# A change to a kernel

A Trainium2 kernel in raw Bass. Each change is traced through the code before it is run; then its result is given, and at the end why.

## The inputs

From the reference program:

~~~python
D_MODEL = 1024
BATCH = 1
SEQ = 1024
DEPTH = 2
DEC_BATCH = 8
DEC_SEQ = 4
PAST_LEN = 8192
PAGE_SIZE = 128
N_MIXERS = 2
BRANCH = D_MODEL
HEAD_DIM = 128
N_HEADS = BRANCH // HEAD_DIM
HEAD_DK = HEAD_DIM
HEAD_DV = HEAD_DIM
CONV_W = 3
HGRN_CHUNK = 64
N_CONV_LAYERS = (DEPTH + 1) // 2
N_HGRN_LAYERS = DEPTH // 2
RMS_EPS = 1e-6
LOG_F_FLOOR = -20.0
kernel_name = "hybrid_shortconv_hgrn2_decode_step"
_drawn_inputs = setup_inputs
def setup_inputs(seed: int = 0) -> dict:
    key = jax.random.key(seed)
    ks = jax.random.split(key, 11)
    E = BRANCH
    return {
        "x_prompt": jax.random.normal(ks[0], (BATCH, SEQ, D_MODEL), jnp.float32),
        "x_sample": jax.random.normal(ks[1], (DEC_BATCH, DEC_SEQ, D_MODEL), jnp.float32),
        "state_conv": jax.random.normal(ks[2], (N_CONV_LAYERS, DEC_BATCH, CONV_W - 1, E), jnp.float32),
        "state_hgrn": 0.5 * jax.random.normal(ks[3], (N_HGRN_LAYERS, DEC_BATCH, N_HEADS, HEAD_DK, HEAD_DV), jnp.float32),
        "norm_pre": 1.0 + 0.05 * jax.random.normal(ks[4], (DEPTH, D_MODEL), jnp.float32),
        "w_in": jax.random.normal(ks[5], (DEPTH, D_MODEL, 4 * E), jnp.float32) * D_MODEL ** -0.5,
        "conv_w": jax.random.normal(ks[6], (N_CONV_LAYERS, CONV_W, E), jnp.float32) * CONV_W ** -0.5,
        "hgrn_lb_logits": 0.5 * jax.random.normal(ks[7], (N_HGRN_LAYERS, E), jnp.float32),
        "hgrn_onorm": 1.0 + 0.05 * jax.random.normal(ks[8], (N_HGRN_LAYERS, HEAD_DV), jnp.float32),
        "w_out": jax.random.normal(ks[9], (DEPTH, E, D_MODEL), jnp.float32) * E ** -0.5,
        "norm_post": 1.0 + 0.05 * jax.random.normal(ks[10], (DEPTH, D_MODEL), jnp.float32),
    }
def setup_inputs(seed=0):
    import zlib
    import numpy as np
    out = dict(_drawn_inputs(seed))
    spreads = {}
    factors = {}
    for name, (base, spread) in spreads.items():
        noise = np.random.default_rng([zlib.crc32(name.encode()), seed]).standard_normal(out[name].shape)
        drawn = base * np.exp(spread * noise) if base else spread * noise
        out[name] = __import__('jax').numpy.asarray(drawn.astype(out[name].dtype))
    for name, factor in factors.items():
        out[name] = (out[name] * factor).astype(out[name].dtype)
    return out
~~~

## The kernel

This version passes the check below. Parts that the changes do not touch are left out, as marked.

~~~python
from contextlib import ExitStack
import concourse.bass as bass
from concourse import mybir
F32 = mybir.dt.float32
F32R = mybir.dt.float32r
U8 = mybir.dt.uint8
ALU = mybir.AluOpType
ACT = mybir.ActivationFunctionType
AX = mybir.AxisListType
P = 128
D = 1024
KT = D // P
NP = 1024
NB, NS = 8, 4
NSAMP = NB * NS
T = NP + NSAMP
CH = T // 3
NCH = 3
CK = NP // P
EPS = 1e-6
F_FLOOR = 2.061153622438558e-09
QSCALE = float(P) ** -0.5
B4 = 4
LEVELS = (4, 8, 16, 32, 64)
MASKED = (4, 8, 16)
TT = CK + 1
HALF = D // 2
ORDER2 = (4, 0, 5, 1, 6, 2, 8, 3, 7)
PARTS = 4
class Events:
    def __init__(self, sem, names):
        self.sem, self.names = sem, list(names)
        self.index = {n: k for k, n in enumerate(self.names)}
        self.cursor = 0
    def now(self, name):
        assert self.names[self.cursor % len(self.names)] == name, (name, self.names[self.cursor % len(self.names)])
        self.cursor += 1
        return self.sem
    def at(self, round_, name):
        return round_ * len(self.names) + self.index[name] + 1
def build(nc, x_prompt, x_sample, state_conv, state_hgrn, norm_pre, w_in, conv_w, lb_logits, onorm,
          w_out, norm_post, y_prompt, y_sample, conv_p, conv_s, hgrn_p, hgrn_s):
    ctx = ExitStack()
    with ctx:
        def sb(name, shape, dt=F32):
            return ctx.enter_context(nc.sbuf_tensor(name, shape, dt))
        def sem(name):
            return ctx.enter_context(nc.semaphore(name))
        REG = 2 * KT * T
        reg_a = sb("reg_a", [P, REG], F32R)
        reg_b = sb("reg_b", [P, REG], F32R)
        wsplit = sb("wsplit", [P, 2, 2, KT, P], F32R)
        wraw = sb("wraw", [P, 2, KT, P])
        def halves(reg):
            return [reg[:, i * KT * T:(i + 1) * KT * T].rearrange("p (k t) -> p k t", k=KT) for i in range(2)]
        def wout_tile(reg, m):
            if m < 2:
                return [wsplit[:, m, i].rearrange("p k c -> p (k c)") for i in range(2)]
            at = 2 * (m - 2) * D
            return [reg[:, at + i * D:at + (i + 1) * D] for i in range(2)]
        ident = sb("ident", [P, P])
        cst = sb("cst", [P, 65])
        PRE, POST, CW, LBL, ONRM = 0, 2 * KT, 4 * KT, 7 * KT, 8 * KT
# ... lines 64 to 69 left out
        ARENA = 11744
# ... lines 71 to 73 left out
            def __init__(self, at=0):
                self.at = at
            def take(self, n):
                self.at += n
                assert self.at <= ARENA, self.at
                return arena[:, self.at - n:self.at]
# ... lines 80 to 93 left out
        UL = 2 + NP
# ... lines 95 to 111 left out
        STK = 3 * NSAMP
# ... lines 113 to 119 left out
        def rows_at(at):
            return arena[:, at:at + D]
        o_x = [rows_at(i * D) for i in range(3)]
        o_n = [rows_at((3 + i) * D) for i in range(2)]
        o_t = rows_at(5 * D + 224 + T)
        o_g = rows_at(8 * T + 64)
        o_tr = [rows_at(8 * T + 64 + (1 + i) * D) for i in range(2)]
        assert 8 * T + 64 + 3 * D <= ARENA
        def o_part(i, half):
            rows = (wraw[:, 0].rearrange("p k c -> p (k c)"), wraw[:, 1].rearrange("p k c -> p (k c)"), r_q, r_vr)[i]
            return rows[:, half * HALF:(half + 1) * HALF]
        bank = [ctx.enter_context(nc.psum_tensor(f"bank{i}", [P, 512], F32)) for i in range(8)]
        x1_dram = nc.dram_tensor("x1_scratch", (T, D), F32, kind="Internal").ap()
# ... lines 133 to 140 left out
        S_AN = Events(sem("start_act_norm"), ["sq", "sd"])
        S_AT = Events(sem("start_act_split"), ["hi"])
        S_DN = Events(sem("start_dve_norm"), ["rs", "xn"])
        S_DT = Events(sem("start_dve_split"), ["ta", "tb"])
        S_LO = Events(sem("start_dve_lo"), ["lo"])
        S_PE = Events(sem("start_pe"), ["ta", "tb"])
        eps_set = sem("eps_set")
        K_PE, K_DVE, K_ACT = sem("const_pe"), sem("const_dve"), sem("const_act")
        C_ACT = Events(sem("conv_act"), ["g0", "g1", "g2", "h0", "h1", "h2"])
        C_DVE = Events(sem("conv_dve"), ["st", "cw", "a0", "a1", "a2", "last", "o0", "o1", "o2", "l0", "l1", "l2"])
        tail_pe, tail_act = sem("state_pe"), sem("state_act")
        y_done, w_used, part_done, part_moved = sem("y_done"), sem("w_out_used"), sem("part_done"), sem("part_moved")
        A_PO = Events(sem("out_act"), ["s0", "s1", "sd1", "sq", "sd2"])
        V_PO = Events(sem("out_dve"), ["ms", "rs", "t0", "t1", "x1", "rs2", "xn"])
        P_TR = Events(sem("turn_pe"), ["ta", "tb"])
        V_TR = Events(sem("turn_dve"), ["ga", "gb", "lo"])
        A_TR = Events(sem("turn_act"), ["hi"])
        A_P2 = Events(sem("out2_act"), ["s0", "s1", "sd1"])
        V_P2 = Events(sem("out2_dve"), ["ms", "rs", "t0", "t1", "x"])
        V_Y = Events(sem("out2_sum"), ["y0", "y1"])
        q_sig, z_sig = sem("q_sig"), sem("z_sig")
        PR = Events(sem("rec_pe"), ["vt", "dg", "L4", "kst", "L8", "os", "L16", "us", "L32", "L64",
                                    "kt", "u", "o0", "o1"])
        VR = Events(sem("rec_dve"), ["lb", "v3", "qc", "k", "fa", "f", "tt", "rf", "rt", "q0", "q2", "q3", "k0", "k2", "k3",
                                     "vl", "vs", "am", "as", "w2", "u2", "qb", "k3c", "kl", "w4", "c4", "u4", "w8", "c8", "u8", "w16", "c16", "u16", "w32", "c32", "u32", "ss",
                                     "sn0", "snew", "w64", "c64", "u64"]
                    + [f"s{c}" for c in range(CK)] + ["r0", "r1", "rs", "rss", "on0", "on1", "ons"])
        AR = Events(sem("rec_act"), ["vh", "vt", "kts", "os", "sqs", "kt", "sq0", "sq1", "sd", "sds"])
# ... lines 169 to 173 left out
        stored = [sem(f"rows_stored{i}") for i in range(3)]
        cout = sem("conv_out")
        NW1, NW2, NW3 = 4 * KT, 5 * KT, 9 * KT
        G_IN2, G_OUT2 = 3 * NW1, 6 * NW1
        def wsrc(w, col):
            return w[:, bass.ds(col, P)].rearrange("(k p) c -> p k c", p=P)
        def emptied(n):
            return n + 1
        def bank_use(n):
            return n - KT
        MID = 6.5
        SPLIT_OUT = {4: (1, 2), 5: (3,), 6: (4,), 7: (5,), 8: (6, 7)}
        def rows_of(i):
            return P if i < CK else NSAMP
        FIRST = ((0, 0), (0, 1), (1, 0), (1, 1), (0, 2), (1, 2), (2, 0), (2, 1), (2, 2))
        block = ctx.enter_context(nc.Block())
        @block.sync
        def _(sp):
            def load_w(n, src, slot, half, guard=True):
                if guard:
                    sp.wait_ge(w_lo, n - 1)
                sp.dma_start(wraw[:, slot], src).then_inc(w_in_s[slot], 16)
            def load_input(i):
                r = rows_of(i)
                src = x_prompt[0, i * P:(i + 1) * P, :] if i < 8 else x_sample.rearrange("b s d -> (b s) d")
                sp.dma_start(st_x[i % 3][0:r, :], src).then_inc(x_in[i % 3], 16)
# ... lines 200 to 204 left out
            for i in range(9):
                if i >= 3:
                    sp.wait_ge(S_DN.sem, S_DN.at(i - 3, "xn"))
                if i:
                    load_input(i)
# ... lines 210 to 218 left out
            def wrows(w, k):
                return w[k * P:(k + 1) * P, :].rearrange("p (k c) -> p k c", k=KT)
            def x_rows(i, out):
                p, s = (y_prompt, y_sample) if out else (x_prompt, x_sample)
                return p[0, i * P:(i + 1) * P, :] if i < CK else s.rearrange("b s d -> (b s) d")
            def load_x(i):
                if i >= 3:
                    sp.wait_ge(V_PO.sem, V_PO.at(i - 3, "xn"))
                    sp.wait_ge(stored[i % 3], 16 * (i // 3))
                sp.dma_start(o_x[i % 3][0:rows_of(i), :], x_rows(i, False)).then_inc(xr_in[i % 3], 16)
            for k in range(KT):
                load_w(NW1 + k, wrows(w_out[0], k), k % 2, None)
# ... lines 231 to 236 left out
            sp.wait_ge(cout, 32)
            sp.dma_start(o_g, norm_post[0:1, :].broadcast_to([P, D])).then_inc(g_in, 16)
            QC, FC, VC, ZC = 0, D, 2 * D, 3 * D
            for i in range(TT):
                if i == 0:
# ... lines 242 to 244 left out
                    load_w(NW2 + 1, wsrc(w_in[1], QC), 1, None)
                sp.wait_ge(V_PO.sem, V_PO.at(i, "x1"))
                sp.dma_start(x1_dram[i * P:i * P + rows_of(i), :], o_x[i % 3][0:rows_of(i), :]).then_inc(stored[i % 3], 16)
                if i + 3 < TT:
                    load_x(i + 3)
# ... lines 250 to 256 left out
            for i in range(3):
                sp.wait_ge(stored[i], 48)
            sp.wait_ge(s0_out, KT * 16)
            sp.wait_ge(sp_out, KT * 16)
            sp.wait_ge(o_lo, KT)
            def load_x1(n):
                i = ORDER2[n]
                if n >= 3:
                    sp.wait_ge(stored[n % 3], 48 + 16 * (n // 3))
                sp.dma_start(o_x[n % 3][0:rows_of(i), :], x1_dram[i * P:i * P + rows_of(i), :]).then_inc(xr_in[n % 3], 16)
            load_x1(0)
            sp.dma_start(o_g, norm_post[1:2, :].broadcast_to([P, D])).then_inc(g_in, 16)
            load_x1(1)
            load_x1(2)
            for n in range(TT):
                i = ORDER2[n]
                sp.wait_ge(V_P2.sem, V_P2.at(n, "x"))
                sp.dma_start(x_rows(i, True), o_x[n % 3][0:rows_of(i), :]).then_inc(stored[n % 3], 16)
                if n + 3 < TT:
                    load_x1(n + 3)
            sp.wait_ge(cout, 32)
            for i in range(3):
                sp.wait_ge(stored[i], 96)
        @block.gpsimd
        def _(pool):
            pool.memset(ident[:, :], 0.0).then_inc(pool_ev.now("id0"), 1)
            pool.wait_ge(pool_ev.sem, pool_ev.at(0, "id0"))
            pool.affine_select(out=ident[:, :], in_=ident[:, :], compare_op=ALU.not_equal, fill=1.0, base=0,
                               pattern=[[-1, P]], channel_multiplier=1).then_inc(pool_ev.now("id"), 1)
            for i, m in enumerate(MASKED):
                scr = st_ms[:, 64 * i:64 * i + 64]
                v = scr.rearrange("p (b r) -> p b r", r=m)
                nb = 64 // m
                pool.memset(scr, 1.0).then_inc(pool_ev.now(f"m{m}a"), 1)
                pool.wait_ge(pool_ev.sem, pool_ev.at(0, f"m{m}a"))
                pool.affine_select(out=v, in_=v, compare_op=ALU.is_ge, fill=0.0, base=0,
                                   pattern=[[-2 * m, nb], [0, m]], channel_multiplier=1).then_inc(pool_ev.now(f"m{m}b"), 1)
                pool.wait_ge(pool_ev.sem, pool_ev.at(0, f"m{m}b"))
                pool.affine_select(out=v, in_=v, compare_op=ALU.is_ge, fill=0.0, base=m - 1,
                                   pattern=[[2 * m, nb], [0, m]], channel_multiplier=-1).then_inc(pool_ev.now(f"m{m}c"), 1)
            for g in range(3):
                own = bmask[g * NSAMP:(g + 1) * NSAMP, :]
                pool.memset(own, 1.0).then_inc(pool_ev.now(f"b{g}a"), 1)
                pool.wait_ge(pool_ev.sem, pool_ev.at(0, f"b{g}a"))
                pool.affine_select(out=own, in_=own, compare_op=ALU.is_ge, fill=0.0, base=0,
                                   pattern=[[-NS, NB]], channel_multiplier=1).then_inc(pool_ev.now(f"b{g}b"), 1)
                pool.wait_ge(pool_ev.sem, pool_ev.at(0, f"b{g}b"))
                pool.affine_select(out=own, in_=own, compare_op=ALU.is_ge, fill=0.0, base=NS - 1,
                                   pattern=[[NS, NB]], channel_multiplier=-1).then_inc(pool_ev.now(f"b{g}c"), 1)
            pool.wait_ge(pool_ev.sem, pool_ev.at(0, "b2c"))
            pool.memset(mask4[:, :], 1.0).then_inc(pool_ev.now("d0"), 1)
            pool.wait_ge(pool_ev.sem, pool_ev.at(0, "d0"))
            v = mask4[:, :].rearrange("p (b r) -> p b r", r=B4)
            pool.affine_select(out=v, in_=v, compare_op=ALU.is_ge, fill=0.0, base=0,
                               pattern=[[-B4, P // B4], [0, B4]], channel_multiplier=1).then_inc(pool_ev.now("d1"), 1)
            pool.wait_ge(pool_ev.sem, pool_ev.at(0, "d1"))
            pool.affine_select(out=v, in_=v, compare_op=ALU.is_ge, fill=0.0, base=0,
                               pattern=[[B4, P // B4], [1, B4]], channel_multiplier=-1).then_inc(pool_ev.now("d2"), 1)
            pool.memset(r_qb[:, :], 0.0).then_inc(pool_ev.now("qb0"), 1)
            def spread_v(h):
                pool.wait_ge(VR.sem, VR.at(h, "vs"))
                pool.tensor_tensor(kv_stk[0:STK, 0:NB * P].rearrange("p (b v) -> p b v", b=NB),
                                   v_stk[0:STK, :].bitcast(F32).unsqueeze(1).broadcast_to([STK, NB, P]),
                                   bmask[0:STK, :].unsqueeze(2).broadcast_to([STK, NB, P]),
                                   ALU.mult).then_inc(pool_rec, 1)
            spread_v(0)
            with pool.Fori(1, KT) as h:
                spread_v(h)
        @block.tensor
        def _(pe):
# ... lines 327 to 338 left out
            def turn_input(i):
                r = rows_of(i)
                pe.wait_ge(S_DN.sem, S_DN.at(i, "xn"))
                if i >= 2:
                    pe.wait_ge(S_DT.sem, S_DT.at(i - 2, "tb"))
                for half in range(2):
                    for k in range(4):
                        kk = half * 4 + k
                        mm = nc.tensor.transpose(bank[pairs[i % 2][half]][:, k * P:k * P + r],
                                                 st_n[i % 2][0:r, kk * P:(kk + 1) * P], ident[0:r, 0:r])
                    mm.then_inc(S_PE.now("ta" if half == 0 else "tb"), 1)
            def group(b, w, src, c, use, mid=None):
                pe.wait_ge(bank_free[b], emptied(use))
                for k in range(KT):
                    if mid and k == KT // 2:
                        mid()
                    rhs = [s[:, k, c * CH:(c + 1) * CH] for s in src]
                    for i, (wi, hi) in enumerate(((0, 0), (1, 0), (0, 1))):
                        mm = nc.tensor.matmul(bank[b][:, 0:CH], w[wi][:, k, :], rhs[hi],
                                              start=(k == 0 and i == 0), stop=(k == KT - 1 and i == 2))
                mm.then_inc(proj_done, 1)
            def slot(i):
                return [wsplit[:, i, 0], wsplit[:, i, 1]]
            h0, o0 = halves(reg_a), halves(reg_b)
            START = {4: (0, 0), 5: (1, 0), 7: (0, 1), 8: (1, 1)}
# ... lines 364 to 373 left out
            def conv_tiles(j, tiles):
                for t in tiles:
                    pe.wait_ge(w_lo, j * 4 + t + 1)
                    for c in range(NCH):
                        group(c, slot(t % 2), h0, c, j * 4 + t)
# ... lines 379 to 382 left out
            for half in range(2):
# ... lines 384 to 387 left out
                mm.then_inc(tail_pe, 1)
            def products(k, halves_, w, src, i, start, stop):
                r = rows_of(i)
                for side, terms in ((0, (0, 1)), (1, (0,))):
                    for b, half in halves_:
                        for wi in terms:
                            mm = nc.tensor.matmul(bank[b][0:r, :], src[side][:, k, i * P:i * P + r],
                                                  w[wi][:, half * HALF:(half + 1) * HALF],
                                                  start=(start and side == 0 and wi == 0), stop=(stop and side == 1))
                return mm
            def turn_rows(i):
                r = rows_of(i)
                pe.wait_ge(V_PO.sem, V_PO.at(i, "xn"))
                if i:
                    pe.wait_ge(V_TR.sem, V_TR.at(i - 1, "gb"))
                for half, name in enumerate(("ta", "tb")):
                    for k in range(4):
                        kk = half * 4 + k
                        mm = nc.tensor.transpose(bank[6 + half][:, k * P:k * P + r],
                                                 o_n[i % 2][0:r, kk * P:(kk + 1) * P], ident[0:r, 0:r])
                    mm.then_inc(P_TR.now(name), 1)
# ... lines 409 to 416 left out
                    for i in range(3):
                        products(k, ((2 * i, 0), (2 * i + 1, 1)), wout_tile(reg_a, k), o0, i, k == 0, False)
            for i in range(3):
                for k in (KT - 2, KT - 1):
                    mm = products(k, ((2 * i, 0), (2 * i + 1, 1)), wout_tile(reg_a, k), o0, i, False, k == KT - 1)
                mm.then_inc(y_done, 1)
            TURN = {(3, 3): 0, (4, 3): 1, (4, 7): 2, (5, 7): 3, (6, 3): 4, (6, 7): 5, (7, 7): 6}
            for i in range(3, TT):
                pe.wait_ge(V_PO.sem, V_PO.at(i - 3, "t1"))
                for k in range(KT):
                    b = 2 * (i % 3)
                    mm = products(k, ((b, 0), (b + 1, 1)), wout_tile(reg_a, k), o0, i, k == 0, k == KT - 1)
                    if k == KT - 1:
                        mm.then_inc(y_done, 1)
                    elif i == TT - 1 and k < 2:
                        mm.then_inc(w_used, 1)
                    if (i, k) in TURN:
                        turn_rows(TURN[i, k])
            h1, o1 = halves(reg_b), halves(reg_a)
            def tokens(c, n=P):
                return slice(c * P, c * P + n)
# ... lines 438 to 450 left out
            def turn_output(h):
                pe.wait_ge(VR.sem, VR.at(h, "ons"))
                for c in range(CK):
                    nc.tensor.transpose(bank[5 + c // 4][:, tokens(c % 4)], r_kt[:, tokens(c)], ident[:, :])
                nc.tensor.transpose(bank[7][:, 256:256 + NSAMP], r_kt[0:NSAMP, CK * P:],
                                    ident[0:NSAMP, 0:NSAMP]).then_inc(ot_done, 1)
            def rec(h, s, last):
# ... lines 458 to 469 left out
                elif s == 3:
# ... lines 471 to 474 left out
                    nc.tensor.matmul(bank[7][0:NSAMP, 0:NSAMP], r_K[:, NP:], r_Q[:, NP:], start=True,
                                     stop=True).then_inc(PR.now("dg"), 1)
                elif s == 4:
                    pe.wait_ge(VR.sem, VR.at(h, "w2"))
# ... lines 479 to 527 left out
            def tile(n, s, use):
                pe.wait_ge(w_lo, n + 1)
                for c in range(NCH):
                    yield lambda c=c, mid=None: group(c, slot(s), h1, c, use, mid)
            for n, (i, c) in enumerate(FIRST):
                pe.wait_ge(w_lo, NW2 + i + 1)
                if i == 0:
                    pe.wait_ge(V_TR.sem, V_TR.at((2, 5, 8)[c], "lo"))
                    pe.wait_ge(V_PO.sem, V_PO.at((6, 6, 7)[c], "t1"))
                group(c, slot(i % 2), h1, c, bank_use(NW2 + i))
                if n < 2:
                    turn_rows(TT - 2 + n)
            def iteration(j, last):
                base = NW2 - 1 + 4 * j
                for t in range(4):
                    runs = list(tile(base + t, (1 + t) % 2, bank_use(base + t)))
                    for c in range(NCH):
                        runs[c](mid=(lambda: rec(j - 1, MID, last)) if 3 * t + c == 7 else None)
                        rec(j - 1, 3 * t + c, last)
            iteration(1, None)
            with pe.Fori(2, KT) as j:
                iteration(j, j - 2)
            def part(n, ks):
                if ks[0] == 0:
                    if n >= NCH:
                        pe.wait_ge(part_moved, n - 2)
                    else:
                        pe.wait_ge(bank_free[n], emptied(bank_use(NW3)))
                for k in ks:
                    mm = products(k, ((n % 3, n % 2),), wout_tile(reg_b, k), o1, n // 2, k == 0, k == KT - 2)
                if ks[-1] == KT - 2:
                    mm.then_inc(part_done, 1)
            def first_parts(*ks):
                for k in ks:
                    pe.wait_ge(w_lo, NW3 + k + 1)
                    if k == 0:
                        pe.wait_ge(o_lo, KT - 1)
                    for n in range(NCH):
                        part(n, (k,))
            others = tuple(range(KT - 1))
            FILL = {4: (0,), 5: (1,), 6: (2, 3), 7: (4,), 8: (5, 6)}
            FILL2 = {9: (3,), 10: (4, 5), 11: (6, 7)}
            runs = list(tile(NW3 - 1, 1, bank_use(NW3 - 1)))
            for s in range(12):
# ... lines 572 to 579 left out
                for n in FILL2.get(s, ()):
                    part(n, others)
            pe.wait_ge(part_moved, 2 * PARTS - 1)
            turn_output(KT - 1)
            pe.wait_ge(part_moved, 2 * PARTS)
            for n, i in enumerate(ORDER2):
                b = 2 * (n % 4)
                where = ((b, 0), (b + 1, 1))
                if n >= 4:
                    pe.wait_ge(V_P2.sem, V_P2.at(n - 4, "t1"))
                elif n == 1:
                    pe.wait_ge(o_rdy, KT)
                if i >= PARTS:
                    for k in range(KT - 1):
                        products(k, where, wout_tile(reg_b, k), o1, i, k == 0, False)
                if n == 0:
                    pe.wait_ge(o_lo, KT)
                    pe.wait_ge(w_lo, NW3 + KT)
                products(KT - 1, where, wout_tile(reg_b, KT - 1), o1, i, i < PARTS, True).then_inc(y_done, 1)
        @block.scalar
        def _(act):
            A = nc.scalar.activation
            def split_hi(s, half, used, dst=None):
                act.wait_ge(w_in_s[s], half * 16)
                act.wait_ge(proj_done, used)
                A(wsplit[:, s, 0] if dst is None else dst, wraw[:, s], ACT.Copy).then_inc(w_hi, 1)
            def normalise(i):
                r = P if i < 8 else NSAMP
                act.wait_ge(x_in[i % 3], 16 * (i // 3 + 1))
                if i:
                    act.wait_ge(S_AN.sem, S_AN.at(i - 1, "sq"))
                A(st_scr[0:r, :], st_x[i % 3][0:r, :], ACT.Square,
                  accum_out=small[0:r, i:i + 1]).then_inc(S_AN.now("sq"), 1)
                act.wait_ge(S_AN.sem, S_AN.at(i, "sq"))
                A(small[0:r, 16 + i:17 + i], small[0:r, i:i + 1], ACT.Sqrt, bias=eps[0:r, :],
                  scale=1.0 / D).then_inc(S_AN.now("sd"), 1)
            def move_v(c):
                act.wait_ge(proj_done, 2 * c + 1)
                A(c_v[:, c * CH:(c + 1) * CH], bank[c][:, 0:CH], ACT.Copy).then_inc(bank_free[c], 1)
# ... lines 619 to 635 left out
            act.wait_ge(S_LO.sem, S_LO.at(8, "lo"))
            def conv_tiles(j, first=False):
                for t in range(1 if first else 0, 4):
                    n3 = 12 * j + 3 * t
# ... lines 640 to 655 left out
            for half in range(2):
                act.wait_ge(tail_pe, 2)
                A(c_last18[0:18, half * 512:(half + 1) * 512], bank[6 + half][0:18, :], ACT.Copy).then_inc(tail_act, 1)
            def square(src, dst, ev, name, col, r):
                A(dst[0:r, :], src, ACT.Square, accum_out=small[0:r, col:col + 1]).then_inc(ev.now(name), 1)
            def col(n, what):
                return 8 * (n % 2) + ("a", "b", "ms", "sd", "rs", "ms2", "sd2", "rs2").index(what)
            def root(n, src, dst, r, scale=1.0 / D):
                return A(small[0:r, col(n, dst):col(n, dst) + 1], small[0:r, col(n, src):col(n, src) + 1], ACT.Sqrt,
                         bias=eps[0:r, :], scale=scale)
            def squares_y(i):
                r = rows_of(i)
                if i >= 2:
                    act.wait_ge(P_TR.sem, P_TR.at(i - 2, "tb"))
                act.wait_ge(y_done, i + 1)
                for half in range(2):
                    square(bank[2 * (i % 3) + half][0:r, :], o_n[i % 2][:, half * HALF:(half + 1) * HALF], A_PO,
                           f"s{half}", col(i, "ab"[half]), r)
            def turned_hi(i):
                r = rows_of(i)
                act.wait_ge(V_TR.sem, V_TR.at(i, "gb"))
                A(halves(reg_b)[0][:, :, i * P:i * P + r], o_tr[i % 2].rearrange("p (k t) -> p k t", k=KT)[:, :, 0:r],
                  ACT.Copy).then_inc(A_TR.now("hi"), 1)
# ... lines 679 to 701 left out
                act.wait_ge(V_PO.sem, V_PO.at(i, "ms"))
# ... lines 703 to 707 left out
                act.wait_ge(V_PO.sem, V_PO.at(i, "x1"))
# ... lines 709 to 718 left out
            def turn_hi(h):
                act.wait_ge(o_rdy, h + 1)
                A(reg_a[:, bass.ds(h * T, T)], r_o, ACT.Copy).then_inc(o_hi, 1)
            states = r_s.rearrange("p (b v) -> p b v", b=NB)
            def rec(h, s, last):
                if s == 1:
                    if last is None:
                        act.wait_ge(V_TR.sem, V_TR.at(TT - 1, "lo"))
                    else:
                        act.wait_ge(sp_out, h * 16)
# ... lines 729 to 754 left out
                elif s == 10:
                    act.wait_ge(PR.sem, PR.at(h, "o1"))
                    for half in range(2):
                        A(r_sq[:, half * 512:(half + 1) * 512], bank[3 + half][:, :], ACT.Square).then_inc(AR.now(f"sq{half}"), 1)
# ... lines 759 to 765 left out
            for n, (i, c) in enumerate(FIRST):
                if n == 6:
                    for k in range(3):
                        act.wait_ge(stored[k], 48)
                    act.wait_ge(V_TR.sem, V_TR.at(TT - 1, "lo"))
                if n:
                    evac("vqf"[i], c, G_IN2 + n + 1, None)
# ... lines 773 to 776 left out
            def iteration(j, last):
                for t, kind in enumerate("qzvf"):
                    for c in range(NCH):
                        if c == 0:
                            split_hi(t % 2, 2 * j + (NW2 + t) // 2 + 1, G_IN2 - 3 + 3 * t + 12 * j)
                        evac(kind, c, G_IN2 - 3 + 3 * t + c + 1 + 12 * j, j - 1)
                        rec(j - 1, 3 * t + c, last)
# ... lines 784 to 786 left out
            def move_parts(first, last):
                for n in range(first, last):
                    act.wait_ge(part_done, n + 1)
                    A(o_part(n // 2, n % 2), bank[n % 3][:, :], ACT.Copy).then_inc(part_moved, 1)
            def split_out(k):
                split_hi(k % 2, (NW3 + k) // 2 + 1, G_OUT2, wout_tile(reg_b, k)[0].rearrange("p (k c) -> p k c", k=KT))
# ... lines 793 to 804 left out
            move_parts(4, 2 * PARTS)
            turn_hi(KT - 1)
            act.wait_ge(o_lo, KT)
            def squares_2(n):
                i = ORDER2[n]
                r = rows_of(i)
                if n >= 2:
                    act.wait_ge(V_P2.sem, V_P2.at(n - 2, "ms"))
                    act.wait_ge(A_P2.sem, A_P2.at(n - 2, "s1"))
                act.wait_ge(y_done, TT + n + 1)
                for half in range(2):
                    if i < PARTS:
                        act.wait_ge(V_Y.sem, V_Y.at(i, f"y{half}"))
                    src = o_part(i, half) if i < PARTS else bank[2 * (n % 4) + half]
                    square(src[0:r, :], o_n[n % 2][:, half * HALF:(half + 1) * HALF], A_P2,
                           f"s{half}", col(n, "ab"[half]), r)
            for n in range(TT):
                r = rows_of(ORDER2[n])
                squares_2(n)
                act.wait_ge(V_P2.sem, V_P2.at(n, "ms"))
                root(n, "ms", "sd", r).then_inc(A_P2.now("sd1"), 1)
        @block.vector
        def _(dve):
            V = nc.vector
            def split_lo(count, s, dst=None, hi=None):
                dve.wait_ge(w_hi, count)
                d, h = (wsplit[:, s, 1], wsplit[:, s, 0]) if dst is None else (dst, hi)
                V.tensor_tensor(d, wraw[:, s], h.bitcast(F32), ALU.subtract).then_inc(w_lo, 1)
# ... lines 833 to 839 left out
            def normalise(i):
                r = P if i < 8 else NSAMP
                dve.wait_ge(S_AN.sem, S_AN.at(i, "sd"))
                V.reciprocal(small[0:r, 32 + i:33 + i], small[0:r, 16 + i:17 + i]).then_inc(S_DN.now("rs"), 1)
                dve.wait_ge(S_DN.sem, S_DN.at(i, "rs"))
                if i >= 2:
                    dve.wait_ge(S_PE.sem, S_PE.at(i - 2, "tb"))
                V.tensor_scalar(st_n[i % 2][0:r, :], st_x[i % 3][0:r, :], small[0:r, 32 + i:33 + i], None,
                                ALU.mult).then_inc(S_DN.now("xn"), 1)
            h_hi, h_lo = halves(reg_a)
            def start_lo(i):
                r = P if i < 8 else NSAMP
                dve.wait_ge(S_AT.sem, S_AT.at(i, "hi"))
                V.tensor_tensor(h_lo[:, :, i * P:i * P + r], st_t[i % 2].rearrange("p (k t) -> p k t", k=KT)[:, :, 0:r],
                                h_hi[:, :, i * P:i * P + r].bitcast(F32), ALU.subtract).then_inc(S_LO.now("lo"), 1)
# ... lines 855 to 878 left out
            dve.wait_ge(K_DVE, 6)
            V.tensor_scalar(lb[:, 1], lb[:, 0], -1.0, 1.0, ALU.mult, ALU.add).then_inc(K_DVE, 1)
            dve.wait_ge(pool_ev.sem, pool_ev.at(0, "qb0"))
            for i, m in enumerate(MASKED):
# ... lines 883 to 885 left out
            accs = c_acc[:, NP:].rearrange("p (b s) -> p b s", b=NB)
            def conv_tiles(j, first=False):
                for t in range(4):
                    n3 = 12 * j + 3 * t
# ... lines 890 to 897 left out
                    if t == 1:
                        for c in range(NCH):
                            dve.wait_ge(proj_done, 2 * c + 2 if first else n3 + (c + 1))
                            dve.wait_ge(bank_free[c], emptied(4 * j + 1))
                            a, b = c * CH, min((c + 1) * CH, NP)
# ... lines 903 to 912 left out
                        for w in (1, 2):
# ... lines 914 to 916 left out
                            V.scalar_tensor_tensor(accs, us[:, :, w:w + NS], c_w[:, w:w + 1], accs, ALU.mult,
                                                   ALU.add).then_inc(C_DVE.now(f"a{w}"), 1)
                        V.tensor_copy(c_last[:, bass.ds(j * 18, 2)], c_u[:, NP:NP + 2])
                        V.tensor_copy(c_last[:, bass.ds(j * 18 + 2, 16)].rearrange("p (b w) -> p b w", b=NB),
# ... lines 921 to 936 left out
                            V.tensor_tensor(reg_b[:, bass.ds(KT * T + c * CH + j * T, CH)], c_o[:, c * CH:(c + 1) * CH],
                                            reg_b[:, bass.ds(j * T + c * CH, CH)].bitcast(F32),
                                            ALU.subtract).then_inc(C_DVE.now(f"l{c}"), 1)
            conv_tiles(0, True)
            with dve.Fori(1, KT) as j:
                conv_tiles(j)
            def col(n, what, r):
                at = 8 * (n % 2) + ("a", "b", "ms", "sd", "rs", "ms2", "sd2", "rs2").index(what)
                return small[0:r, at:at + 1]
            def scaled_y(n, r, V_ev, A_ev, sources, x_ready):
                dve.wait_ge(A_ev.sem, A_ev.at(n, "s1"))
                V.tensor_tensor(col(n, "ms", r), col(n, "a", r), col(n, "b", r), ALU.add).then_inc(V_ev.now("ms"), 1)
                dve.wait_ge(A_ev.sem, A_ev.at(n, "sd1"))
                V.reciprocal(col(n, "rs", r), col(n, "sd", r)).then_inc(V_ev.now("rs"), 1)
                dve.wait_ge(V_ev.sem, V_ev.at(n, "rs"))
                for half in range(2):
                    part = slice(half * HALF, (half + 1) * HALF)
                    V.scalar_tensor_tensor(o_t[0:r, part], sources[half][0:r, :], col(n, "rs", r), o_g[0:r, part],
                                           ALU.mult, ALU.mult).then_inc(V_ev.now(f"t{half}"), 1)
                dve.wait_ge(V_ev.sem, V_ev.at(n, "t1"))
                dve.wait_ge(xr_in[n % 3], x_ready)
                return V.tensor_tensor(o_x[n % 3][0:r, :], o_x[n % 3][0:r, :], o_t[0:r, :], ALU.add)
            def turned(i):
                r = rows_of(i)
                dst = o_tr[i % 2].rearrange("p (k t) -> p k t", k=KT)
                if i >= 2:
                    dve.wait_ge(A_TR.sem, A_TR.at(i - 2, "hi"))
                    dve.wait_ge(V_TR.sem, V_TR.at(i - 2, "lo"))
                for half, (name, g_name) in enumerate((("ta", "ga"), ("tb", "gb"))):
                    dve.wait_ge(P_TR.sem, P_TR.at(i, name))
                    src = bank[6 + half][:, :].rearrange("p (k t) -> p k t", k=4)[:, :, 0:r]
                    first = PRE + KT + 4 * half
                    g = cst[:, first:first + 4].unsqueeze(2).broadcast_to([P, 4, r])
                    V.tensor_tensor(dst[:, 4 * half:4 * half + 4, 0:r], src, g, ALU.mult).then_inc(V_TR.now(g_name), 1)
            def turned_lo(i):
                r = rows_of(i)
                hh, hl = halves(reg_b)
                dve.wait_ge(A_TR.sem, A_TR.at(i, "hi"))
                V.tensor_tensor(hl[:, :, i * P:i * P + r], o_tr[i % 2].rearrange("p (k t) -> p k t", k=KT)[:, :, 0:r],
                                hh[:, :, i * P:i * P + r].bitcast(F32), ALU.subtract).then_inc(V_TR.now("lo"), 1)
            for k in range(1, KT):
                hi, lo = [w.rearrange("p (k c) -> p k c", k=KT) for w in wout_tile(reg_a, k)]
                split_lo(NW1 + k + 1, k % 2, lo, hi)
            dve.wait_ge(g_in, 16)
            for i in range(TT):
                r = rows_of(i)
                if i:
                    dve.wait_ge(V_PO.sem, V_PO.at(i - 1, "x1"))
                scaled_y(i, r, V_PO, A_PO, [bank[2 * (i % 3) + half] for half in range(2)],
                         16 * (i // 3 + 1)).then_inc(V_PO.now("x1"), 1)
                if i == TT - 2:
                    split_lo(NW2 + 1, 0)
                if i:
                    turned(i - 1)
                dve.wait_ge(A_PO.sem, A_PO.at(i, "sd2"))
                V.reciprocal(col(i, "rs2", r), col(i, "sd2", r)).then_inc(V_PO.now("rs2"), 1)
                dve.wait_ge(V_PO.sem, V_PO.at(i, "rs2"))
                V.tensor_scalar(o_n[i % 2][0:r, :], o_x[i % 3][0:r, :], col(i, "rs2", r), None,
                                ALU.mult).then_inc(V_PO.now("xn"), 1)
                if i:
                    turned_lo(i - 1)
# ... lines 998 to 1001 left out
            def pairs(ap, m):
                v = ap.rearrange("p (b two r) -> p b two r", two=2, r=m)
                return v[:, :, 0, :], v[:, :, 1, :]
# ... lines 1005 to 1029 left out
            def every(ap, n, i):
                return ap.rearrange("p (b n) -> p b n", n=n)[:, :, i]
            def prepare(h):
# ... lines 1033 to 1039 left out
                V.tensor_scalar(r_K, r_kr, lbh[:, 1:2], None, ALU.mult).then_inc(VR.now("k"), 1)
                V.tensor_scalar(r_f, r_f, lbh[:, 1:2], lbh[:, 0:1], ALU.mult, ALU.add).then_inc(VR.now("fa"), 1)
                dve.wait_ge(VR.sem, VR.at(h, "fa"))
                V.tensor_scalar(r_f, r_f, F_FLOOR, None, ALU.max).then_inc(VR.now("f"), 1)
                dve.wait_ge(VR.sem, VR.at(h, "f"))
                V.tensor_tensor(r_tt[:, :], every(r_f, 2, 0), every(r_f, 2, 1), ALU.mult).then_inc(VR.now("tt"), 1)
            def gate(h):
                dve.wait_ge(ot_done, h + 1)
                for a, b, src in ((0, 512, bank[5][:, :]), (512, NP, bank[6][:, :]), (NP, T, bank[7][:, 256:256 + NSAMP])):
                    ins = V.scalar_tensor_tensor(r_o[:, a:b], src, cst[:, ONRM:ONRM + 1], r_g[:, a:b], ALU.mult, ALU.mult)
                ins.then_inc(o_rdy, 1)
            def turn_lo(h):
                dve.wait_ge(o_hi, h + 1)
                V.tensor_tensor(reg_a[:, bass.ds(h * T + KT * T, T)], r_o, reg_a[:, bass.ds(h * T, T)].bitcast(F32),
                                ALU.subtract).then_inc(o_lo, 1)
            def rec(h, s, last):
# ... lines 1056 to 1108 left out
                elif s == 7:
# ... lines 1110 to 1116 left out
                    for half, name in enumerate(("sn0", "snew")):
                        V.tensor_tensor(r_s[:, half * 512:(half + 1) * 512], r_s[:, half * 512:(half + 1) * 512],
                                        bank[5 + half][:, :], ALU.add).then_inc(VR.now(name), 1)
                    level(h, 64)
                elif s == 9:
# ... lines 1122 to 1133 left out
                elif s == 10:
                    for half in range(2):
                        dve.wait_ge(AR.sem, AR.at(h, f"sq{half}"))
                        V.tensor_reduce(small[:, 4 * half:4 * half + 4], r_sq[:, half * 512:(half + 1) * 512]
                                        .rearrange("p (c v) -> p c v", c=4), AX.X, ALU.add).then_inc(VR.now(f"r{half}"), 1)
                    dve.wait_ge(AR.sem, AR.at(h, "sd"))
                    V.reciprocal(small[:, 32:32 + CK], small[:, 16:16 + CK]).then_inc(VR.now("rs"), 1)
                    dve.wait_ge(AR.sem, AR.at(h, "sds"))
                    V.reciprocal(small[0:NSAMP, 32 + CK:33 + CK], small[0:NSAMP, 16 + CK:17 + CK]).then_inc(VR.now("rss"), 1)
# ... lines 1143 to 1150 left out
            def evac(kind, c, j):
                sig, buf = (q_sig, r_q) if kind == "q" else (z_sig, r_g)
                cols = slice(c * CH, (c + 1) * CH)
                dve.wait_ge(sig, 3 * j + (c + 1))
                V.scalar_tensor_tensor(buf[:, cols], buf[:, cols], QSCALE if kind == "q" else 1.0, bank[c][:, 0:CH],
                                       ALU.mult, ALU.mult).then_inc(bank_free[c], 1)
# ... lines 1157 to 1161 left out
            for k in range(3):
                dve.wait_ge(stored[k], 48)
            def iteration(j, last):
                prepare(j - 1)
                for t, kind in enumerate("qzvf"):
                    for c in range(NCH):
                        if kind == "q":
                            evac("q", c, j)
                        elif kind == "z":
                            evac("z", c, j - 1)
                        rec(j - 1, 3 * t + c, last)
                        if c == 0:
                            split_lo(4 * j + (NW2 + t + 1), t % 2)
# ... lines 1175 to 1185 left out
                    split_lo(NW3 + k + 1, k % 2, lo, hi)
            gate(KT - 1)
            turn_lo(KT - 1)
            dve.wait_ge(g_in, 32)
            for n, i in enumerate(ORDER2):
                r = rows_of(i)
                if n:
                    dve.wait_ge(V_P2.sem, V_P2.at(n - 1, "x"))
                sources = [bank[2 * (n % 4) + half] for half in range(2)]
                if i < PARTS:
                    dve.wait_ge(y_done, TT + n + 1)
                    dve.wait_ge(part_moved, 2 * i + 2)
                    for half in range(2):
                        V.tensor_tensor(o_part(i, half), o_part(i, half), sources[half][:, :],
                                        ALU.add).then_inc(V_Y.now(f"y{half}"), 1)
                    sources = [o_part(i, half) for half in range(2)]
                scaled_y(n, r, V_P2, A_P2, sources, 48 + 16 * (n // 3 + 1)).then_inc(V_P2.now("x"), 1)
_INS = ["x_prompt", "x_sample", "state_conv", "state_hgrn", "norm_pre", "w_in", "conv_w", "hgrn_lb_logits",
        "hgrn_onorm", "w_out", "norm_post"]
_OUTS = [(1, NP, D), (NB, NS, D), (1, 1, 2, D), (1, NB, 2, D), (1, 1, KT, P, P), (1, NB, KT, P, P)]
def kernel(**inputs):
    import numpy as _np
    import concourse.bacc as _bacc
    from concourse.bass_utils import run_bass_kernel_spmd as _run
    nc = _bacc.Bacc("TRN2", target_bir_lowering=False, num_devices=1)
    arrays, args = {}, []
    for name in _INS:
        a = _np.ascontiguousarray(inputs[name])
        arrays[f"in_{name}"] = a
        args.append(nc.dram_tensor(f"in_{name}", a.shape, F32, kind="ExternalInput").ap())
    for i, shape in enumerate(_OUTS):
        args.append(nc.dram_tensor(f"out_{i}", shape, F32, kind="ExternalOutput").ap())
# ... lines 1218 to 1221 left out
~~~

## The check

Each version is built for the chip and then run in the instruction-level simulator with its race detector on. The run must end, and the outputs must be finite and agree with the reference within bounds. A version can fail by a data race, a semaphore race, a deadlock, NaN or inf, wrong values, a read of memory that it has not written, or a refusal by the build. The simulator fills memory that was never written with NaN and refuses most reads of bytes that still belong to an earlier tile.

## Change 1, to the kernel above

~~~diff
--- before.py
+++ after.py
@@ -151,12 +151,13 @@
         tail_pe, tail_act = sem("state_pe"), sem("state_act")
         y_done, w_used, part_done, part_moved = sem("y_done"), sem("w_out_used"), sem("part_done"), sem("part_moved")
         A_PO = Events(sem("out_act"), ["s0", "s1", "sd1", "sq", "sd2"])
-        V_PO = Events(sem("out_dve"), ["ms", "rs", "t0", "t1", "x1", "rs2", "xn"])
+        V_PO = Events(sem("out_dve"), ["t0", "t1", "ms", "rs", "x1", "rs2", "xn"])
         P_TR = Events(sem("turn_pe"), ["ta", "tb"])
         V_TR = Events(sem("turn_dve"), ["ga", "gb", "lo"])
         A_TR = Events(sem("turn_act"), ["hi"])
         A_P2 = Events(sem("out2_act"), ["s0", "s1", "sd1"])
-        V_P2 = Events(sem("out2_dve"), ["ms", "rs", "t0", "t1", "x"])
+        V_P2 = Events(sem("out2_dve"), ["t0", "t1", "ms", "rs", "x"])
+        first_half_x = sem("first_half_x")
         V_Y = Events(sem("out2_sum"), ["y0", "y1"])
         q_sig, z_sig = sem("q_sig"), sem("z_sig")
         PR = Events(sem("rec_pe"), ["vt", "dg", "L4", "kst", "L8", "os", "L16", "us", "L32", "L64",
@@ -270,13 +271,19 @@
             load_x1(2)
             for n in range(TT):
                 i = ORDER2[n]
+                if n == TT - 1:
+                    sp.wait_ge(first_half_x, 1)
+                    sp.dma_start(x_rows(i, True)[:, 0:HALF], o_x[n % 3][0:rows_of(i), 0:HALF]).then_inc(stored[n % 3], 16)
+                    sp.wait_ge(V_P2.sem, V_P2.at(n, "x"))
+                    sp.dma_start(x_rows(i, True)[:, HALF:], o_x[n % 3][0:rows_of(i), HALF:]).then_inc(stored[n % 3], 16)
+                    continue
                 sp.wait_ge(V_P2.sem, V_P2.at(n, "x"))
                 sp.dma_start(x_rows(i, True), o_x[n % 3][0:rows_of(i), :]).then_inc(stored[n % 3], 16)
                 if n + 3 < TT:
                     load_x1(n + 3)
             sp.wait_ge(cout, 32)
             for i in range(3):
-                sp.wait_ge(stored[i], 96)
+                sp.wait_ge(stored[i], 96 + 16 * (i == (TT - 1) % 3))
         @block.gpsimd
         def _(pool):
             pool.memset(ident[:, :], 0.0).then_inc(pool_ev.now("id0"), 1)
@@ -589,6 +596,12 @@
                     pe.wait_ge(V_P2.sem, V_P2.at(n - 4, "t1"))
                 elif n == 1:
                     pe.wait_ge(o_rdy, KT)
+                if n == TT - 1:
+                    for half in range(2):
+                        for k in range(KT):
+                            mm = products(k, where[half:half + 1], wout_tile(reg_b, k), o1, i, k == 0, k == KT - 1)
+                        mm.then_inc(y_done, 1)
+                    continue
                 if i >= PARTS:
                     for k in range(KT - 1):
                         products(k, where, wout_tile(reg_b, k), o1, i, k == 0, False)
@@ -811,8 +824,8 @@
                 if n >= 2:
                     act.wait_ge(V_P2.sem, V_P2.at(n - 2, "ms"))
                     act.wait_ge(A_P2.sem, A_P2.at(n - 2, "s1"))
-                act.wait_ge(y_done, TT + n + 1)
                 for half in range(2):
+                    act.wait_ge(y_done, TT + n + 1 + (half if n == TT - 1 else 0))
                     if i < PARTS:
                         act.wait_ge(V_Y.sem, V_Y.at(i, f"y{half}"))
                     src = o_part(i, half) if i < PARTS else bank[2 * (n % 4) + half]
@@ -943,19 +956,23 @@
             def col(n, what, r):
                 at = 8 * (n % 2) + ("a", "b", "ms", "sd", "rs", "ms2", "sd2", "rs2").index(what)
                 return small[0:r, at:at + 1]
-            def scaled_y(n, r, V_ev, A_ev, sources, x_ready):
-                dve.wait_ge(A_ev.sem, A_ev.at(n, "s1"))
+            def scaled_y(n, r, V_ev, A_ev, sources, x_ready, split=False):
+                for half in range(2):
+                    dve.wait_ge(A_ev.sem, A_ev.at(n, f"s{half}"))
+                    part = slice(half * HALF, (half + 1) * HALF)
+                    V.tensor_tensor(o_t[0:r, part], sources[half][0:r, :], o_g[0:r, part],
+                                    ALU.mult).then_inc(V_ev.now(f"t{half}"), 1)
                 V.tensor_tensor(col(n, "ms", r), col(n, "a", r), col(n, "b", r), ALU.add).then_inc(V_ev.now("ms"), 1)
                 dve.wait_ge(A_ev.sem, A_ev.at(n, "sd1"))
                 V.reciprocal(col(n, "rs", r), col(n, "sd", r)).then_inc(V_ev.now("rs"), 1)
                 dve.wait_ge(V_ev.sem, V_ev.at(n, "rs"))
-                for half in range(2):
-                    part = slice(half * HALF, (half + 1) * HALF)
-                    V.scalar_tensor_tensor(o_t[0:r, part], sources[half][0:r, :], col(n, "rs", r), o_g[0:r, part],
-                                           ALU.mult, ALU.mult).then_inc(V_ev.now(f"t{half}"), 1)
-                dve.wait_ge(V_ev.sem, V_ev.at(n, "t1"))
                 dve.wait_ge(xr_in[n % 3], x_ready)
-                return V.tensor_tensor(o_x[n % 3][0:r, :], o_x[n % 3][0:r, :], o_t[0:r, :], ALU.add)
+                if split:
+                    V.scalar_tensor_tensor(o_x[n % 3][0:r, 0:HALF], o_t[0:r, 0:HALF], col(n, "rs", r), o_x[n % 3][0:r, 0:HALF],
+                                           ALU.mult, ALU.add).then_inc(first_half_x, 1)
+                part = slice(HALF if split else 0, D)
+                return V.scalar_tensor_tensor(o_x[n % 3][0:r, part], o_t[0:r, part], col(n, "rs", r), o_x[n % 3][0:r, part],
+                                              ALU.mult, ALU.add)
             def turned(i):
                 r = rows_of(i)
                 dst = o_tr[i % 2].rearrange("p (k t) -> p k t", k=KT)
@@ -1199,7 +1216,7 @@
                         V.tensor_tensor(o_part(i, half), o_part(i, half), sources[half][:, :],
                                         ALU.add).then_inc(V_Y.now(f"y{half}"), 1)
                     sources = [o_part(i, half) for half in range(2)]
-                scaled_y(n, r, V_P2, A_P2, sources, 48 + 16 * (n // 3 + 1)).then_inc(V_P2.now("x"), 1)
+                scaled_y(n, r, V_P2, A_P2, sources, 48 + 16 * (n // 3 + 1), n == TT - 1).then_inc(V_P2.now("x"), 1)
 _INS = ["x_prompt", "x_sample", "state_conv", "state_hgrn", "norm_pre", "w_in", "conv_w", "hgrn_lb_logits",
         "hgrn_onorm", "w_out", "norm_post"]
 _OUTS = [(1, NP, D), (NB, NS, D), (1, 1, 2, D), (1, NB, 2, D), (1, 1, KT, P, P), (1, NB, KT, P, P)]
~~~

### Trace

1. The diff, hunk by hunk.
 - Events: `V_PO` becomes t0, t1, ms, rs, x1, rs2, xn; `V_P2` becomes t0, t1, ms, rs, x. New semaphore `first_half_x`.
 - SP: at n = 8 the output row goes out as two half-width DMAs, both incrementing `stored[2]`; the last wait becomes 112 for i = 2.
 - PE: at n = 8 the products run one half at a time, banks 0 then 1, with two increments of `y_done`.
 - ACT: `squares_2` waits on `y_done` per half, one higher for half 1 at n = 8.
 - DVE: `scaled_y` writes `o_t = y * g` right after each square, then ms and rs, then `o_x = o_t * rs + o_x`, in two pieces for the last trip.
 - The caller passes `n == TT - 1` as `split`.

2. Does the order of `now()` calls match the new lists? `scaled_y` issues t0, t1, ms, rs, and the caller adds x1 or x. In the first loop rs2 and xn follow. Both sequences match, so the builder's assertion holds. Other users name events through `at`, so indices follow: `V_P2.at(0,"t1")` is 2, `at(8,"x")` is 45.

3. Does t1 still mean that the PSUM banks are free? PE waits `V_PO.at(i - 3, "t1")` and `V_P2.at(n - 4, "t1")`. DVE issues t1 after `dve.wait_ge(A_ev.sem, A_ev.at(n, "s1"))`, so both ACT squares are complete, and counting t1 includes t0. The later `x` reads only `o_t`, `o_x` and `small`, no bank. In trips of the second loop with i < 4 the banks are read by y0 and y1; ACT waits for those before s0 and s1, and t1 follows s1. `FIRST` waits t1 of tiles 6, 6, 7 for banks 0, 1, 2, which are those tiles' banks. The earlier release is sound.

4. Can DVE and ACT now meet in one bank? t0 starts after s0 and reads the even bank while ACT may square the odd bank. Those are different banks, and the Trainium skill's PSUM page confines collisions to a shared bank and quadrant. t1 reads the odd bank only after s1. For `o_part` sources, half 0 was written by y0; ACT waited y0 before s0, so t0 is ordered after it.

5. `o_t` hazards. Is the earlier write of t0 unsafe against the previous read? The reader is the x1 or x instruction of trip n-1; the callers wait `V_PO.at(i - 1, "x1")` or `V_P2.at(n - 1, "x")` before `scaled_y`. On the read side, DVE waits for rs on the same counter, whose value includes t0 and t1. At trip 0, s0 already follows ACT's earlier work; in the second loop also `act.wait_ge(o_lo, KT)` and `y_done`. The gain `o_g` is covered by `g_in` 16 and 32.

6. Statistics columns, alternating by n % 2. ms reads a and b after the s1 wait in the loop's second trip. ACT may overwrite a and b of n-2 only after `V_P2.at(n - 2, "ms")`; in the first loop `P_TR.at(i - 2, "tb")` follows xn of i-2, which follows ms. sd of trip n is written after ms of n, well past rs of n-2. rs of n is written after x of n-1, so the reader of n-2 is past. These all hold.

7. Could moving ms behind t0 and t1 form a cycle? ACT's root waits ms; ms needs t0 and t1 only in DVE order, and these need s0 and s1, which ms needed before anyway. The PE release needs fewer events than before, since t1 no longer waits for sd1. Part of the ACT loop of the first projection is left out; the printed waits in it, ms and x1, keep their meaning. No cycle appears.

8. Last PE trip, n = 8. `ORDER2[8]` is 7, so i is not below 4 and none of its sum was parked in `o_part`. Banks are 2 * (8 % 4) = 0 and 1; the wait is t1 of n = 4. For half 0, k runs 0 to 7 with start at k = 0, side 0, wi 0 and stop at k = 7, side 1: 24 matmuls, three terms per k, as in the normal path. Half 1 repeats them into bank 1. One `first_mm` clears only its own bank, so the halves do not disturb each other. `where[half:half + 1]` stays a tuple of one pair. The `continue` skips only the old products; the `o_lo` and `w_lo` waits belong to n = 0.

9. `y_done` values. Nine increments come from the first part, then eight for n = 0 to 7 give 17, then 18 and 19. ACT at n = 8 waits 9 + 8 + 1 = 18 for half 0 and 19 for half 1. Can DVE's wait `TT + n + 1` be met early by the extra increment? It runs only for i < 4, whose last trip is n = 7, value 17, before the extra one. PE alone increments, in order.

10. `stored[2]`. The first phase leaves 48; n = 2 brings 64, n = 5 brings 80, and the two halves at n = 8 bring 112. The load for n = 8 waits 48 + 32 = 80, met only after n = 5's store since nothing later can run first. The Trainium skill's DMA page warns that two DMAs in flight on one semaphore make intermediate counts ambiguous; the only wait after them is 96 + 16 = 112, the full sum. `stored[0]` and `stored[1]` still end at 96.

11. The split store. The first DMA waits `first_half_x` 1, incremented once, by the DVE write of columns 0 to 511. While it reads, DVE writes columns 512 to 1023: disjoint bytes. The second DMA waits x = 45. Both DRAM halves are disjoint as well.

12. Operands. `tensor_tensor` takes one PSUM and one SBUF input. The final `scalar_tensor_tensor` has SBUF inputs starting at partition 0, an fp32 [r, 1] scalar and output equal to in1 at identical positions. `xr_in` is awaited before `o_x` is read. Algebra: (y·g)·rs + x equals the former y·rs·g + x up to rounding.

13. Weighing: no count, bank or byte range is left open. The riskiest access is t0 reading a bank or `o_part` before the second square; the per-half wait on `s{half}` closes it. The `stored[2]` total of 112 is the next tightest, and it adds up. The forecast is that the version passes.

Verdict before the run: it passes the check (chance of passing: 95 in 100).

### Result

The version passed the check.

## Why change 1 passed

A near version failed with a data race:

~~~text
PsumBankConflict: PSUM bank conflict (core 0): Activation READ(bank0) and the earlier DVE READ(bank0) both use PSUM bank 0, partitions 0-31, and nothing orders them: the earlier instruction is DVE instruction #322 and engine Activation is only synchronized with DVE instructions through #321.
Prior Instruction I-4658 : DVE TensorTensor wait:S[y_done]>=1 out=[dt.float32@arena_set+6400:[[11744, 128], [1, 512]]] in=[dt.float32@bank0_set:[[512, 128], [1, 512]], dt.float32@arena_set+8512:[[11744, 128], [1, 512]]] op=AluOpType.mult  update:S[out_dve]++1
[cut]
~~~

From that version to this one (the hunks that bear on the fault; 3 others are left out):

~~~diff
--- before.py
+++ after.py
@@ -961,11 +957,10 @@
                 at = 8 * (n % 2) + ("a", "b", "ms", "sd", "rs", "ms2", "sd2", "rs2").index(what)
                 return small[0:r, at:at + 1]
-            def scaled_y(n, r, V_ev, A_ev, sources, x_ready, ready, split=False):
+            def scaled_y(n, r, V_ev, A_ev, sources, x_ready, split=False):
                 for half in range(2):
-                    ready(half)
+                    dve.wait_ge(A_ev.sem, A_ev.at(n, f"s{half}"))
                     part = slice(half * HALF, (half + 1) * HALF)
                     V.tensor_tensor(o_t[0:r, part], sources[half][0:r, :], o_g[0:r, part],
                                     ALU.mult).then_inc(V_ev.now(f"t{half}"), 1)
-                dve.wait_ge(A_ev.sem, A_ev.at(n, "s1"))
                 V.tensor_tensor(col(n, "ms", r), col(n, "a", r), col(n, "b", r), ALU.add).then_inc(V_ev.now("ms"), 1)
                 dve.wait_ge(A_ev.sem, A_ev.at(n, "sd1"))
@@ -1006,5 +1001,5 @@
                     dve.wait_ge(V_PO.sem, V_PO.at(i - 1, "x1"))
                 scaled_y(i, r, V_PO, A_PO, [bank[2 * (i % 3) + half] for half in range(2)],
-                         16 * (i // 3 + 1), lambda half: dve.wait_ge(y_done, i + 1)).then_inc(V_PO.now("x1"), 1)
+                         16 * (i // 3 + 1)).then_inc(V_PO.now("x1"), 1)
                 if i == TT - 2:
                     split_lo(NW2 + 1, 0)
@@ -1215,5 +1210,4 @@
                     dve.wait_ge(V_P2.sem, V_P2.at(n - 1, "x"))
                 sources = [bank[2 * (n % 4) + half] for half in range(2)]
-                ready = lambda half: dve.wait_ge(y_done, TT + n + 1 + (half if n == TT - 1 else 0))
                 if i < PARTS:
                     dve.wait_ge(y_done, TT + n + 1)
@@ -1223,6 +1217,5 @@
                                         ALU.add).then_inc(V_Y.now(f"y{half}"), 1)
                     sources = [o_part(i, half) for half in range(2)]
-                    ready = lambda half: dve.wait_ge(V_Y.sem, V_Y.at(i, f"y{half}"))
-                scaled_y(n, r, V_P2, A_P2, sources, 48 + 16 * (n // 3 + 1), ready, n == TT - 1).then_inc(V_P2.now("x"), 1)
+                scaled_y(n, r, V_P2, A_P2, sources, 48 + 16 * (n // 3 + 1), n == TT - 1).then_inc(V_P2.now("x"), 1)
 _INS = ["x_prompt", "x_sample", "state_conv", "state_hgrn", "norm_pre", "w_in", "conv_w", "hgrn_lb_logits",
         "hgrn_onorm", "w_out", "norm_post"]
~~~

The change moves the DVE product `o_t = y * g` ahead of the statistics, so DVE now reads each y bank next to ACT's square of it, no longer after the root. The place where it could most easily break is that shared read. The line that holds it is `dve.wait_ge(A_ev.sem, A_ev.at(n, f"s{half}"))`, placed inside the half loop before the multiply: DVE reads a bank only after ACT's square of that bank has completed.

The near version replaced that wait by `ready(half)`, which for the first loop is `dve.wait_ge(y_done, i + 1)`. ACT's square in trip 0, the trip of the message, also waits only on `y_done` in `squares_y`. Both engines were then released by the same matmul, and the message reports Activation READ(bank0) against a DVE READ(bank0), the DVE TensorTensor carrying `wait:S[y_done]>=1`. Two reads suffice: the Trainium skill's PSUM page counts reads against reads as a collision in one bank and quadrant.

The same wait also makes t1 imply s0 and s1. PE's waits on t1 therefore still cover ACT's reads.

On a chip. No chip run of this version is shown, and a pass in the simulator leaves that open.

The trace in hindsight. The forecast was right. Step 4 decided it, with step 3 for the release of the banks to PE: s0 before t0 and s1 before t1, bank by bank. One sentence of step 12 does not hold in every trip: in the second loop, where i is below 4, the source of the `tensor_tensor` is `o_part`, so both inputs are in SBUF; this does not change the verdict. The recounts agree: `y_done` 9 + 8 = 17, then 18 and 19; `stored[2]` 48, 64, 80, 112; `V_P2.at(8,"x")` 8 * 5 + 5 = 45; 24 matmuls per half. Step 7 touched the partly unprinted ACT loop of the first projection and said so; the pass settles that no deadlock arises there in the simulator.

To carry over. When a change moves a VectorE read of a PSUM bank earlier, beside a ScalarE read of it, check that a wait orders the two reads; a wait on the matmuls alone releases both engines at once.
